# A change to a kernel

A Trainium2 kernel in raw Bass. Each change is traced through the code before it is run; then its result is given, and at the end why.

## The inputs

From the reference program:

~~~python
D_MODEL = 1024
BATCH = 1
SEQ = 256
DEPTH = 1
HEAD_DIM = 64
DIFF_HEADS = 4
DIFF_V_DIM = 2 * HEAD_DIM
DSA_HEADS = 4
DSA_LATENT = 128
DSA_V_DIM = 64
IDX_HEADS = 8
IDX_DIM = 32
DSA_TOPK_MAX = 256
MOBA_HEADS = 4
MOBA_BLOCK = 256
MOBA_TOPK_MAX = 3
N_BUCKETS = 32
MAX_DISTANCE = 128
N_BIAS_HEADS = DIFF_HEADS + DSA_HEADS + MOBA_HEADS
D_FF = 4 * D_MODEL
Q_BLOCK = 128
MOBA_Q_CHUNK = 32
EPS = 1e-6
A_Q = DIFF_HEADS * 2 * HEAD_DIM
A_K = DIFF_HEADS * 2 * HEAD_DIM
A_V = DIFF_HEADS * DIFF_V_DIM
B_Q = DSA_HEADS * DSA_LATENT
B_KV = DSA_LATENT
B_IQ = IDX_HEADS * IDX_DIM
B_IK = IDX_DIM
B_IW = IDX_HEADS
C_QKV = MOBA_HEADS * HEAD_DIM
G_COLS = 3 * D_MODEL
SPLIT_SIZES = (A_Q, A_K, A_V, B_Q, B_KV, B_IQ, B_IK, B_IW, C_QKV, C_QKV, C_QKV, G_COLS)
IN_COLS = A_Q + A_K + A_V + B_Q + B_KV + B_IQ + B_IK + B_IW + 3 * C_QKV + G_COLS
DEPTH_2 = 2
EXPAND = 2
D_MIX = EXPAND * D_MODEL
D_CONV = D_MIX // 2
D_RET = D_MIX - D_CONV
CONV_GROUPS = 8
CONV_K = 3
RET_HEADS = 8
def setup_inputs(seed=0):
    out = dict(first_inputs(seed))
    for name, value in second_inputs(seed + 1).items():
        if name != "x":
            out[name + "_2"] = value
    return out
def setup_inputs(seed=0):
    import zlib
    import numpy as np
    out = dict(_drawn_inputs(seed))
    spreads = {}
    factors = {'gate_b': 8.0, 'diff_subln': 3.589, 'dsa_kv_norm': 5.648}
    for name, (base, spread) in spreads.items():
        noise = np.random.default_rng([zlib.crc32(name.encode()), seed]).standard_normal(out[name].shape)
        drawn = base * np.exp(spread * noise) if base else spread * noise
        out[name] = __import__('jax').numpy.asarray(drawn.astype(out[name].dtype))
    for name, factor in factors.items():
        out[name] = (out[name] * factor).astype(out[name].dtype)
    return out
~~~

## The kernel

This version passes the check below. Parts that the changes do not touch are left out, as marked.

~~~python
import math
from contextlib import ExitStack
import numpy as np
import concourse.bass as bass
from concourse import mybir
F32 = mybir.dt.float32
F32R = mybir.dt.float32r
I32 = mybir.dt.int32
ALU = mybir.AluOpType
ACT = mybir.ActivationFunctionType
AX = mybir.AxisListType
P = 128
D = 1024
T = 256
# ... lines 15 to 17 left out
NH = 4
# ... lines 19 to 64 left out
class Chain:
    def __init__(self, eng, sem):
        self.eng, self.sem, self.n, self.g, self.per, self.start = eng, sem, 0, None, 0, 0
    def __call__(self, ins):
        self.n += 1
        ins.then_inc(self.sem, 1)
# ... lines 71 to 80 left out
def _build(nc, ctx, xT, weights, ada, c_row, cols, dl, relb, onehot, ident_d, flip_d, cmask_d, decay, positions, w_uv, out):
    def tile_in(stack, name, shape, dt=F32):
        return stack.enter_context(nc.sbuf_tensor(name, shape, dt))
    def keep(name, shape, dt=F32):
        return tile_in(ctx, name, shape, dt)
    def sem(name):
        return ctx.enter_context(nc.semaphore(name))
# ... lines 88 to 138 left out
    kv_r = pA("kv_r", [P, T])
    stA.close()
    gates = p1("gates", [P, 24, T])
    wuv = p1("wuv", [P, NH, HD])
    kvT = p1("kvT", [P, T])
    kv_tok = p1("kv_tok", [P, QT, P])
    o_mid = p1("o_mid", [P, T])
    bqT = p1("bqT", [P, NH, T])
    ob_hi = p1("ob_hi", [P, 2, T], F32R)
    ob_lo = p1("ob_lo", [P, 2, T], F32R)
    oc_hi = p1("oc_hi", [P, 2, T], F32R)
    oc_lo = p1("oc_lo", [P, 2, T], F32R)
    stB = ExitStack()
    pB = lambda name, shape, dt=F32: tile_in(stB, name, shape, dt)
    bias = pB("bias", [P, 12, T])
    with ExitStack() as early:
        x_sq = tile_in(early, "x_sq", [P, KC, T])
    aqT = pB("aqT", [P, 2, T])
    akT = pB("akT", [P, 2, T])
    cqT = pB("cqT", [P, 2, T])
    ckT = pB("ckT", [P, 2, T])
    score = pB("score", [P, 3 * P])
    top8 = pB("top8", [P, 8])
    cmask = pB("cmask", [P, T])
    o_raw = pB("o_raw", [P, NH, T])
    probT = pB("probT", [P, 2, 3 * P])
    o_var = pB("o_var", [P, NH, T])
    nmax = pB("nmax", [P, 16, 2])
    psum_ = pB("psum_", [P, 16, 2])
    rsum = pB("rsum", [P, 16, 2])
    lnorm = pB("lnorm", [P, 4, 2])
    stB.close()
    stC = ExitStack()
    pC = lambda name, shape, dt=F32: tile_in(stC, name, shape, dt)
# ... lines 173 to 179 stand in the diff
    ph1.close()
    st0 = ExitStack()
    p0 = lambda name, shape, dt=F32: tile_in(st0, name, shape, dt)
    p0("pad_ada", [P, 6 * D])
    ada_more = p0("ada_more", [P, 2, 2 * D])
    relb_s = p0("relb_s", [N_BUCKETS + 1, 12])
    hot = p0("hot", [N_BUCKETS + 1, 3 * P])
    p0("pad_kv", [P, P + 4])
    dlb = p0("dlb", [P, 4 * HD])
    dlp = p0("dlp", [P, 2 * HD])
    tab_s = p0("tab_s", [12, 3 * P])
    st0.close()
    ph2 = ExitStack()
    p2 = lambda name, shape, dt=F32: tile_in(ph2, name, shape, dt)
    pad3 = p2("pad3", [P, 6, D])
    h_hi = p2("h_hi", [P, 32, T], F32R)
    h_lo = p2("h_lo", [P, 32, T], F32R)
    relu_h = p2("relu_h", [P, 2, T])
    h_full = p2("h_full", [P, 2, T])
    ph2.close()
    ph3 = ExitStack()
    p3 = lambda name, shape, dt=F32: tile_in(ph3, name, shape, dt)
    dec = p3("dec", [P, RH, 3 * P])
    with ExitStack() as early:
        pos_i = tile_in(early, "pos_i", [P, T], I32)
        pos_f = tile_in(early, "pos_f", [P, T])
        ang = tile_in(early, "ang", [P, 2, T])
        turns = tile_in(early, "turns", [P, 2, T])
        part_turn = tile_in(early, "part_turn", [P, 2, T])
    mix_hi = p3("mix_hi", [P, 2 * KC, T], F32R)
    mix_lo = p3("mix_lo", [P, 2 * KC, T], F32R)
    ret = p3("ret", [P, RH, T])
    ret_sq = p3("ret_sq", [P, RH, T])
    zsil = p3("zsil", [P, RH, T])
    qr = p3("qr", [P, 2, T])
    kr = p3("kr", [P, 2, T])
    rt1 = p3("rt1", [P, T])
    rv = p3("rv", [P, 2, T])
    rt2 = p3("rt2", [P, T])
    vfr = p3("vfr", [P, 2, T])
    vtr = p3("vtr", [P, 2, QT, P])
    sdec = p3("sdec", [P, 2, 3 * P])
    th = p3("th", [P, 2, T])
    th_c = p3("th_c", [P, 2, T])
    cc = p3("cc", [P, 2, T])
    cv = p3("cv", [P, 2, T + 2])
    cy = p3("cy", [P, 2, T])
    with ExitStack() as early:
        zr = tile_in(early, "zr", [P, 2, T])
    o_out = p3("o_out", [P, KC, T])
    rows = p3("rows", [P, 3, T])
    ph3.close()
    tab_d = nc.dram_tensor("tab_scratch", [12, 3 * P], F32, kind="Internal").ap()
    mm = [ctx.enter_context(nc.psum_tensor(f"mm{i}", [P, 512], F32)) for i in range(4)]
    ps_both = ctx.enter_context(nc.psum_tensor("ps_s", [P, 2 * 512], F32))
# ... lines 235 to 240 stand in the diff
        ones_ready act_own dve_own start_act start_dve tab_done tab_evac
        x_squared stat_done var_ready rstd_ready t_ready uhi_ready ulo_ready
        iw_tr iw_ready idx_done relu_ready idx_used kv_squared kv_stat kv_var kv_rstd kvT_ready kv_tr kv_tok_ready
        s_done s_taken max_ready exp_ready p_ready t_done pt_ready o_done o_taken vt_done vt_ready
        uv_done uv_taken osq_ready ostat_done ovar_ready orstd_ready ofin_ready oah_ready oal_ready
        obh_ready
        m_ready mh_ready ml_ready sq_ready
        hh_ready hl_ready
        row_kept r1_kept nf_ready
        rot_ready rv_tr rv_ready rs_done rs_taken ro_done ret_taken retsq_ready th_ready
        rstat_done rvar_ready rrstd_ready yr_ready yrh_ready mixr_ready yc_ready ych_ready mixc_ready
        start_in ada_used och_ready sq_used root_ready diag_ready r1_ready x3_ready sq_summed y_ready x_pool x_new""".split()
    S = {n: sem(n) for n in names}
    raw_in = [S[f"raw_in{i}"] for i in range(RAW_PAIRS)]
    taken = [S[f"taken{i}"] for i in range(4)]
    ada_in = [S[f"ada_in{i}"] for i in range(4)]
    def col(name, i=0):
        return vec[:, COLS[name] + i:COLS[name] + i + 1]
    maps = []
    for h in range(NH):
        for m in range(2):
            maps.append(("a", h, m))
    maps += [("b", h, 0) for h in range(NH)] + [("c", h, 0) for h in range(NH)]
    heads = [("a", h) for h in range(NH)] + [("b", h) for h in range(NH)] + [("c", h) for h in range(NH)]
    maps_of = {r: [i for i, m in enumerate(maps) if m[:2] == heads[r]] for r in range(12)}
    s_at = {12 + 3 * r: r for r in range(12)}
    exp_at = {c + 1: r for c, r in s_at.items()}
    norm_at = {c + 2: r for c, r in s_at.items()}
    t_at = {c + 3: r for c, r in s_at.items()}
    o_at = {c + 4: r for c, r in s_at.items()}
    SUB_AT = {17 + 3 * h: h for h in range(NH)}
    UV_AT = {29 + 3 * h: h for h in range(NH)}
    VT_AT = {13 + 3 * h: 1 + h for h in range(NH)} | {25: 5, 28: 6}
    ADA_AT = [c for c in range(1, 48) if c % 6 in (1, 2, 4)]
# ... lines 275 to 358 left out
    def _(pool):
        def low(g, c):
# ... lines 361 to 372 left out
            for e in range(4):
                at = slice(e * quarter, (e + 1) * quarter)
                ins = nc.gpsimd.tensor_tensor(w_lo[:, s, at], r[:, at], hi[:, at], ALU.subtract)
            ins.then_inc(S["lo_pool"], 2 if (c == 3 or c > 4 and c % 4 == 2) else 1)
        own = Chain(pool, S["pool_own"])
# ... lines 378 to 387 left out
        def x_adds(l):
            pool.wait_ge(S["x3_ready"], KC)
            for j in range(1, KC, 2):
                pool.wait_ge(S["y_ready"], KC * l + j + 1)
                G.tensor_tensor(x[:, j, :], x[:, j, :], o_out[:, j, :], ALU.add).then_inc(S["x_pool"], 1)
# ... lines 393 to 408 left out
    def _(pe):
# ... lines 410 to 416 left out
        def unit(g, c, o, rhs_hi, rhs_lo, ready=None, parts=1, first=True, last=True, turn=(8, 2)):
# ... lines 418 to 422 left out
            for q in range(parts):
                oo = o + q
                if first and oo >= 4:
                    pe.wait_ge(taken[oo % 4], lin(g, per_o, oo // 4))
# ... lines 427 to 438 left out
        def first_units(n, c, o, ready, hi=u_hi, lo=u_lo, warm=None, behind=None):
            for q in range(n):
                pe.wait_ge(S["hi_ready"], c + q + 1)
                low_ready(None, c + q)
                if o + q >= 4:
                    pe.wait_ge(taken[(o + q) % 4], (o + q) // 4)
# ... lines 445 to 458 left out
        def keep_warm(n, o):
            if o >= 4:
                pe.wait_ge(taken[o % 4], o // 4)
# ... lines 462 to 473 left out
        def spread(n):
# ... lines 475 to 479 left out
            if n == 2:
                pe.wait_ge(S["diag_ready"], DIAGS[n] + 1)
                nc.tensor.matmul(ps_s[1][:, 0:T], ones[:, :], diag[:, 0:2, :], start=True, stop=True)\
                    .then_inc(S["r1_ready"], 1)
        def ada_columns(a):
# ... lines 485 to 487 left out
            for k in range(KC):
                i = nc.tensor.matmul(ps_t[:, 496 + j:497 + j], slot[:, D + k * P:D + (k + 1) * P], cond[:, k:k + 1],
# ... lines 490 to 503 left out
        def iw_transpose():
            pe.wait_ge(taken[C_IW % 4], 1)
# ... lines 506 to 508 left out
            for t in range(QT):
                i = nc.tensor.transpose(ps_t[:, 8 * t:8 * t + 8], iwf[:, t * P:(t + 1) * P], ident[0:8, 0:8])
            i.then_inc(S["iw_tr"], 1)
        def index_scores(n):
            t, hh = n // 4, n % 4
            if n == 0:
                ada_read(pe, 2 * KC - 1)
                pe.wait_ge(S["cond_copied"], 1)
                for c in (C_IQ, C_IQ + 1, C_IK):
                    pe.wait_ge(taken[c % 4], c // 4 + 1)
# ... lines 519 to 521 left out
            for half in range(2):
                i = nc.tensor.matmul(ps_s[n % 2][:, half * T:half * T + nk],
# ... lines 524 to 531 left out
        def kv_transpose():
            pe.wait_ge(S["kvT_ready"], 1)
            t_wait("kv_tok_ready", 1)
            for t in range(QT):
                i = nc.tensor.transpose(ps_t[:, t * P:(t + 1) * P], kvT[:, t * P:(t + 1) * P], ident[:, :])
            i.then_inc(S["kv_tr"], 1)
        vt_users = [("kv", 0)] + [("a", h) for h in range(NH)] + [("c", j) for j in range(2)]
        def v_transpose(n):
            kind, h = vt_users[n]
            c = C_A + 3 * h + 2 if kind == "a" else C_C + 3 * h + 2
            pe.wait_ge(taken[c % 4], c // 4 + 1)
            t_wait("vt_ready", n)
            for t in range(QT):
                i = nc.tensor.transpose(ps_t[:, t * P:(t + 1) * P], vf[:, n % 2, t * P:(t + 1) * P], ident[:, :])
            i.then_inc(S["vt_done"], 1)
        def q_and_k(r, m):
            kind, h = heads[r]
            if kind == "a":
                return aqT[m * HD:(m + 1) * HD, h % 2, :], akT[m * HD:(m + 1) * HD, h % 2, :]
            if kind == "b":
# ... lines 552 to 554 left out
        def scores(r):
            kind, h = heads[r]
            last_c = {"a": C_A + 3 * h + 1, "b": C_BQ + h, "c": C_C + 3 * (h // 2) + 1}[kind]
            for c in (last_c - 1, last_c):
                pe.wait_ge(taken[c % 4], c // 4 + 1)
            if r == 0:
                pe.wait_ge(S["relu_ready"], 8)
            for e, m in enumerate(maps_of[r]):
# ... lines 563 to 565 left out
                bank = ps_s[m % 2]
# ... lines 567 to 569 left out
        def prob_transpose(r):
# ... lines 571 to 573 left out
            nc.tensor.transpose(ps_t[:, 0:P], pm[:, T:T + P], flip[:, :])
            nc.tensor.transpose(ps_t[:, P:T], pm[:, 0:P], flip[:, :])
            nc.tensor.transpose(ps_t[:, T:T + P], pm[:, P:T], flip[:, :]).then_inc(S["t_done"], 1)
        def outputs(r):
            kind, h = heads[r]
# ... lines 579 to 581 left out
            if kind == "a":
                v, dst = v_tok[:, h, :, :], ps_o[:, 0:T]
            elif kind == "b":
# ... lines 585 to 591 left out
        def up_values(h):
            pe.wait_ge(S["o_taken"], NH + h + 1)
            t_wait("uv_taken", h + 1)
            dst = ps_t[HD * (h % 2):HD * (h % 2) + HD, 0:T]
# ... lines 596 to 605 left out
        def first_ready(k, t):
            if k in POOL_LO:
                pe.wait_ge(S["ulo_first"], POOL_LO.index(k) + 1)
            else:
                pe.wait_ge(S["ulo_ready"], by_dve_lo.index(k) + 1)
        uh = lambda k: u_hi[:, k, :]
        ul = lambda k: u_lo[:, k, :]
        for c in range(N_QKV + N_GATE):
            if c == 0:
                first_units(FIRST, c, c, first_ready, warm=CHUNK_WARM)
                pe.wait_ge(S["tab_in"], 2 * 16)
                nc.tensor.matmul(ps_t[0:12, 0:3 * P], relb_s[:, :], hot[:, :], start=True, stop=True)\
                    .then_inc(S["tab_done"], 1)
            elif c >= FIRST:
                unit(None, c, c, uh, ul)
            if c == 1:
                iw_transpose()
            if 4 <= c <= 11:
                index_scores(c - 4)
            if c == 5:
                kv_stat()
            if c == 9:
                kv_transpose()
            if c in VT_AT:
                v_transpose(VT_AT[c])
            if c in s_at:
                scores(s_at[c])
            if c in o_at:
                outputs(o_at[c])
            if c in t_at:
                prob_transpose(t_at[c])
            if c in UV_AT:
                up_values(UV_AT[c])
            if c in SUB_AT:
                subln_stat(SUB_AT[c])
# ... lines 641 to 647 stand in the diff
            if kind == "c":
                pe.wait_ge(S["o_taken"], 12)
            parts = 2 if kind == "a" else 4
            unit(None, U_BR + n, o, lambda k: src_hi[:, k, :], lambda k: src_lo[:, k, :], parts=parts)
            o += parts
        for j in range(KC):
            unit(None, U_WO + j, O_WO + j, lambda k: m_hi[:, k, :], lambda k: m_lo[:, k, :],
                 ready=(lambda k, t: pe.wait_ge(S["ml_ready"], k + 1)) if j == 0 else None)
        def norm_stat(n, o, two=False):
            keep_warm(WARM[0], o)
            stat(n, two)
            keep_warm(WARM[1], o)
            spread(n)
            keep_warm(WARM[2], o)
        def stat(n, two=False):
            pe.wait_ge(S["sq_used"], SQ_ADDED[n] + KC - 1)
            pe.wait_ge(S["sq_ready"], SQ_BASE[n] + KC)
            o_wait("var_ready", n + 1)
            for e in range(2 if two else 1):
                for t in range(QT):
                    col_, tok = ps_o[:, 2 * e + t:2 * e + t + 1], slice(t * P, (t + 1) * P)
                    nc.tensor.matmul(col_, acc[:, e, tok], ones[:, 0:1], start=True, stop=False)
                    i = nc.tensor.matmul(col_, sq[:, 1, e, tok], ones[:, 0:1], start=False, stop=True)
            i.then_inc(S["stat_done"], 1)
        norm_stat(1, O_F1)
        first_units(2, U_F1, O_F1, u_ready(1))
        for i in range(2, 8):
            unit(None, U_F1 + i, O_F1 + i, uh, ul)
        with pe.Fori(0, 3) as g:
            for i in range(8):
                unit(g, U_F1 + 8 + i, O_F1 + 8 + i, uh, ul)
        with pe.Fori(0, 2) as g:
            for j in range(4):
                for q in range(4):
                    if j == 0:
# ... lines 683 to 685 left out
        for l in range(LAYERS):
            uA = U_LAYER + LAYER_UNITS * l
            oA = O_LAYER + LAYER_OUTS * l
            def v_tr(g, o, H, h):
                pe.wait_ge(taken[o % 4], lin(g, 2, o // 4 + 1))
# ... lines 691 to 694 left out
                for t in range(QT):
                    n = nc.tensor.transpose(ps_t[:, t * P:(t + 1) * P], vfr[:, h % 2, t * P:(t + 1) * P], ident[:, :])
                n.then_inc(S["rv_tr"], 1)
            def ret_scores(g, H, h):
# ... lines 699 to 703 left out
                b = ps_s[h % 2]
# ... lines 705 to 722 left out
            def x_stat(j):
                pe.wait_ge(S["sq_ready"], SQ_BASE[4] + j + 1)
                for t in range(QT):
                    i = nc.tensor.matmul(ps_s[t][:, 0:1], sq[:, j % 2, j // 2 % 2, t * P:(t + 1) * P], ones[:, 0:1],
# ... lines 727 to 804 left out
    def _(act):
        own = Chain(act, S["act_own"])
        A = nc.scalar.activation
        def high(g, c):
# ... lines 809 to 814 left out
            A(w_hi[:, c % SLOTS, :], r, ACT.Copy).then_inc(S["hi_ready"], 1)
        act.wait_ge(S["c_in"], 16)
        for half in range(2):
            A(cond_b[:, 512 * half:512 * half + 512], c_b[:, 512 * half:512 * half + 512], ACT.Tanh, scale=0.5)\
                .then_inc(S["th_half"], 1)
        act.wait_ge(S["small_in"], 16)
        for e, name in enumerate(("norm_mix", "norm_mlp")):
            A(gain[:, e, :], vec[:, COLS[name]:COLS[name] + KC], ACT.Copy, scale=0.5).then_inc(S["gain_ready"], 1)
        A(cond[:, :], vec[:, COLS["c"]:COLS["c"] + KC], ACT.Tanh, scale=0.5).then_inc(S["cond_th"], 1)
# ... lines 824 to 838 left out
        for k in range(KC):
# ... lines 840 to 844 left out
            if k in POOL_LO:
                own(A(t_u[:, k % 2, :], t_u[:, k % 2, :], ACT.Identity, bias=mod[:, SHIFT1, k:k + 1]))
                A(u_hi[:, k, :], t_u[:, k % 2, :], ACT.Copy).then_inc(S["uhi_ready"], 1)
# ... lines 848 to 853 left out
        def take(c, dst, w=P):
            A(dst, mm[c % 4][0:w, 0:T], ACT.Copy).then_inc(taken[c % 4], 1)
        def take_reversed(c, dst, w=P):
            src = mm[c % 4][0:w, 0:T].rearrange("p (t q) -> p t q", t=QT)[:, :, ::-1]
            A(dst.rearrange("p (t q) -> p t q", t=QT), src, ACT.Copy).then_inc(taken[c % 4], 1)
        def qkv_evac(c):
# ... lines 860 to 865 left out
            elif c == C_KV:
                take(c, kvf[:, :])
                act.wait_ge(taken[c % 4], c // 4 + 1)
# ... lines 869 to 890 left out
        def act_iw():
            act.wait_ge(S["iw_tr"], 1)
            A(iw[:, :, :], ps_t[:, 0:16], ACT.Copy).then_inc(S["iw_ready"], 1)
        def act_relu(n):
# ... lines 895 to 899 left out
            src = ps_s[n % 2][:, :].rearrange("p (e k) -> p e k", e=2)[:, :, 0:nk]
            dst = relu_s[:, n % 2, :].rearrange("p (e k) -> p e k", e=2)[:, :, 0:nk]
            A(dst, src, ACT.Relu).then_inc(S["relu_ready"], 1)
        def act_kv_tok():
            act.wait_ge(S["kv_tr"], 1)
            A(kv_tok[:, :, :], ps_t[:, 0:T], ACT.Copy).then_inc(S["kv_tok_ready"], 1)
        def act_vt(n):
            kind, h = ("a", n - 1) if n <= NH else ("c", n - 1 - NH)
            act.wait_ge(S["vt_done"], n)
            A(v_tok[:, h, :, :] if kind == "a" else cv_tok[:, h, :, :], ps_t[:, 0:T], ACT.Copy)\
# ... lines 910 to 916 left out
        def act_pt(r):
# ... lines 918 to 920 left out
            A(probT[:, r % 2, :], ps_t[:, 0:3 * P], ACT.Copy).then_inc(S["pt_ready"], 1)
        def act_o(r):
            kind, h = heads[r]
            act.wait_ge(S["o_done"], r + 1)
            if kind == "a":
                A(o_raw[:, h, :], ps_o[:, 0:T], ACT.Copy).then_inc(S["o_taken"], 1)
                act.wait_ge(S["o_taken"], r + 1)
                A(o_var[:, h, :], o_raw[:, h, :], ACT.Square).then_inc(S["osq_ready"], 1)
            elif kind == "b":
                if h:
                    act.wait_ge(S["uv_done"], h)
                A(o_mid[:, :], ps_o[:, 0:T], ACT.Copy).then_inc(S["o_taken"], 1)
            else:
                e = h % 2
                A(oc_hi[e * HD:(e + 1) * HD, h // 2, :], ps_o[e * HD:(e + 1) * HD, 0:T], ACT.Copy)\
                    .then_inc(S["och_ready"], 1)
        def act_uv(h):
            e = h % 2
            act.wait_ge(S["uv_done"], h + 1)
            A(ob_hi[e * HD:(e + 1) * HD, h // 2, :], ps_t[e * HD:(e + 1) * HD, 0:T], ACT.Copy)\
                .then_inc(S["obh_ready"], 1)
        def act_gate(c):
            j = c - N_QKV
            A(gates[:, j, :], mm[c % 4][:, 0:T], ACT.Tanh, scale=0.5, bias=half_gb[:, j:j + 1])\
                .then_inc(taken[c % 4], 1)
        for c in range(N_QKV + N_GATE):
# ... lines 947 to 949 left out
            if c == 0:
                act.wait_ge(S["tab_done"], 1)
                A(tab_s[:, :], ps_t[0:12, 0:3 * P], ACT.Copy).then_inc(S["tab_evac"], 1)
                act.wait_ge(S["tab_evac"], 1)
                act.dma_start(tab_d, tab_s[:, :]).then_inc(S["tab_out"], 16)
            if c == 10:
                act.wait_ge(S["start_dve"], 1)
                A(lam[:, 2:4], lam[:, 0:2], ACT.Exp).then_inc(S["start_act"], 1)
            if c in LOAD_AT:
                ada_load(act, LOAD_AT[c])
            if c == 1:
                act_iw()
            if 4 <= c <= 11:
                act_relu(c - 4)
            if c == 6:
                act.wait_ge(S["kv_var"], 1)
                A(kv_r[:, :], kv_v[:, :], ACT.Sqrt).then_inc(S["kv_rstd"], 1)
            if c == 9:
                act_kv_tok()
            if c in exp_at:
                for m in maps_of[exp_at[c]]:
                    act_exp(m)
            if c in VT_AT:
                act_vt(VT_AT[c])
            if c in o_at:
                act_o(o_at[c])
            if c in t_at:
                act_pt(t_at[c])
            if c in UV_AT:
                act_uv(UV_AT[c])
            if c == ROOT_AT:
                act.wait_ge(S["ovar_ready"], NH)
                A(o_var[:, :, :], o_var[:, :, :], ACT.Sqrt).then_inc(S["orstd_ready"], 1)
            if OAH_AT <= c < OAH_AT + NH:
                h = c - OAH_AT
                act.wait_ge(S["ofin_ready"], h + 1)
                A(oa_hi[:, h, :], o_raw[:, h, :], ACT.Copy).then_inc(S["oah_ready"], 1)
        for n, (kind, q) in enumerate(BR_UNITS):
            act.wait_ge(S["unit_done"], U_BR + n + 1)
# ... lines 989 to 998 stand in the diff
                    act.wait_ge(S["sq_summed"], j - 3)
            elif n == 5 and j < 2:
                act.wait_ge(S["sq_summed"], KC - 1 + j)
            elif j != 1 and SQ_ADDED[n] + j:
                act.wait_ge(S["sq_used"], SQ_ADDED[n] + max(j - 1, 0))
            elif n > 1:
                act.wait_ge(S["stat_done"], n)
            if scale is None:
                A(sq[:, j % 2, j // 2 % 2 if n == 4 else 0, :], src, ACT.Square).then_inc(S["sq_ready"], 1)
            else:
                own(A(sq[:, j % 2, 0, :], src, ACT.Square))
                A(sq[:, j % 2, 1, :], src, ACT.Square, scale=scale).then_inc(S["sq_ready"], 1)
        for j in range(KC):
            o = O_WO + j
            act.wait_ge(S["unit_done"], U_WO + j + 1)
            high(None, U_WO + j + SLOTS)
            if j in (2, 4):
                ada_load(act, 21 + j // 2)
            act.wait_ge(taken[o % 4], o // 4 + 1)
            square_x(1, j, x[:, j, :])
        root(1)
        ada_read(act, 4 * KC - 1)
        make_u_hi(1, SHIFT2)
        def up_turn(g, base):
            for i in range(8):
                c, o, f = U_F1 + base + i, O_F1 + base + i, base + i
                act.wait_ge(S["unit_done"], lin(g, 8, c + 1))
                if f >= 2:
                    act.wait_ge(S["hl_ready"], lin(g, 8, f - 1))
                A(relu_h[:, f % 2, :], mm[o % 4][:, 0:T], ACT.Relu).then_inc(taken[o % 4], 1)
                high(g, c + SLOTS)
                act.wait_ge(taken[o % 4], lin(g, 2, o // 4 + 1))
                dst = h_hi[:, f, :] if g is None else h_hi[:, bass.ds(g * 8 + f, 1), :][:, 0, :]
                A(dst, relu_h[:, f % 2, :], ACT.Square).then_inc(S["hh_ready"], 1)
# ... lines 1033 to 1039 left out
        for j in range(KC):
            for q in range(4):
# ... lines 1042 to 1045 left out
                if c == U_F2 + SIN_AT:
                    act.wait_ge(S["trig_ready"], 1)
                    A(sinT[:, :], ang[:, 1, :], ACT.Sin).then_inc(S["start_act"], 1)
                    A(cosT[:, :], ang[:, 0, :], ACT.Sin, scale=0.5).then_inc(S["start_act"], 1)
            o = O_F2 + j
            act.wait_ge(taken[o % 4], o // 4 + 1)
            A(u_hi[:, j, :], x[:, j, :], ACT.Identity, scale=nf_pre[:, j:j + 1]).then_inc(S["uhi_ready"], 1)
            square_x(2, j, x[:, j, :], scale=col("norm_final", j))
        high(None, U_LAYER + SLOTS - 1)
        for l in range(LAYERS):
# ... lines 1056 to 1058 left out
            def a_turn(g, n0):
# ... lines 1060 to 1062 left out
                def v_copy(i, h):
                    if hb + h >= 2:
                        act.wait_ge(S["rv_tr"], lin(g, 2, hb + h - 1))
                    A(vfr[:, h, :], mm[(o0 + i) % 4][:, 0:T], ACT.Copy).then_inc(taken[(o0 + i) % 4], 1)
                def vt_copy(h):
# ... lines 1068 to 1070 left out
                    for t in range(QT):
                        r = tok_r[:, R_COL[l] + t:R_COL[l] + t + 1]
                        ins = A(vtr[:, h, t, :], ps_t[:, t * P:(t + 1) * P], ACT.Identity, scale=r)
                    ins.then_inc(S["rv_ready"], 1)
                def z_tanh(i, h):
                    act.wait_ge(taken[(o0 + i) % 4], lin(g, 2, (o0 + i) // 4 + 1))
                    A(th[:, h, :], zr[:, h, :], ACT.Tanh, scale=0.5).then_inc(S["th_ready"], 1)
                def o_copy(h):
# ... lines 1079 to 1082 left out
                    A(dst, ps_o[:, 0:T], ACT.Copy).then_inc(S["ret_taken"], 1)
# ... lines 1084 to 1103 left out
            def conv_high(g, n):
                act.wait_ge(S["yc_ready"], lin(g, 2, 8 * l + n + 1))
                dst = mix_hi[:, n, :] if g is None else mix_hi[:, bass.ds(g * 2 + n, 1), :][:, 0, :]
                A(dst, cy[:, n % 2, :], ACT.Copy, scale=0.5).then_inc(S["ych_ready"], 1)
            def b_turn(g, n0):
                c0, o0 = uA + 32 + 8 * n0, oA + 32 + 8 * n0
                for e in range(2):
                    n = 2 * n0 + e
                    for i in range(4):
# ... lines 1113 to 1115 left out
                        if i == 3:
                            act.wait_ge(taken[o % 4], lin(g, 2, o // 4 + 1))
                            A(th_c[:, e, :], zr[:, e, :], ACT.Tanh, scale=0.5).then_inc(S["th_ready"], 1)
# ... lines 1119 to 1124 left out
                        if i == 2:
                            act.wait_ge(S["yr_ready"], lin(g, 2, 8 * l + n + 1))
                            dst = mix_hi[:, KC + n, :] if g is None else mix_hi[:, bass.ds(g * 2 + KC + n, 1), :][:, 0, :]
                            A(dst, qr[:, e, :], ACT.Copy, scale=0.5).then_inc(S["yrh_ready"], 1)
# ... lines 1129 to 1132 left out
            for j in range(KC):
                for q in range(2):
                    c = uA + 64 + 2 * j + q
                    act.wait_ge(S["unit_done"], c + 1)
                    if q == 1:
                        o = oA + 64 + j
                        square_x(3 + 2 * l, j, mm[o % 4][:, 0:T])
                        A(o_out[:, j, :], mm[o % 4][:, 0:T], ACT.Identity, scale=col("post", KC * l + j))\
                            .then_inc(taken[o % 4], 1)
                    high(None, c + SLOTS)
            root(3 + 2 * l)
            if l + 1 < LAYERS:
                for j in range(KC):
                    act.wait_ge(S["x_pool" if j % 2 else "x_new"], j // 2 + 1)
                    A(u_hi[:, j, :], x[:, j, :], ACT.Identity, scale=col("pre", KC * (l + 1) + j))\
# ... lines 1148 to 1150 left out
    def _(dve):
        own = Chain(dve, S["dve_own"])
        V = nc.vector
        def low(g, c):
# ... lines 1155 to 1164 left out
            ins = V.tensor_tensor(w_lo[:, s, :], r, w_hi[:, s, :].bitcast(F32), ALU.subtract)
            if g is None and c == 4:
                ins.then_inc(S["lo_first"], 1)
            else:
                ins.then_inc(S["lo_dve"], 8 if g is None and c == 7 else 4)
        for half in range(2):
            at = slice(512 * half, 512 * half + 512)
            dve.wait_ge(S["th_half"], half + 1)
            V.scalar_tensor_tensor(ps_s[half][:, :], cond_b[:, at], 1.0, c_b[:, at], ALU.add, ALU.mult)\
                .then_inc(S["row_ready"], 1)
        dve.wait_ge(S["cond_th"], 1)
        V.scalar_tensor_tensor(cond[:, :], cond[:, :], 1.0, vec[:, COLS["c"]:COLS["c"] + KC], ALU.add, ALU.mult)\
            .then_inc(S["cond_ready"], 1)
        for e, (m, name) in enumerate(((SCALE1, "norm_mix"), (SCALE2, "norm_mlp"))):
            own(V.scalar_tensor_tensor(a_pre[:, e, :], vec[:, COLS["ada_b"] + KC * m:COLS["ada_b"] + KC * (m + 1)], 1.0,
                                       vec[:, COLS[name]:COLS[name] + KC], ALU.add, ALU.mult))
        dve.wait_ge(S["gain_ready"], 2)
        def ada_step(a):
            if a in PE_TILES:
                return
            if a < 2 * KC:
                m, j = (SCALE1, SHIFT1)[a % 2], a // 2
                row = ps_both[:, :]
# ... lines 1188 to 1200 left out
            V.tensor_tensor_reduce(out=tile, in0=tile, in1=row, scale=factor, scalar=start,
                                   op0=ALU.mult, op1=ALU.add, accum_out=dst).then_inc(S["ada_used"], 1)
# ... lines 1203 to 1205 left out
        def variance_in(n):
            if n == 0:
                dve.wait_ge(S["stat_done"], 1)
                for t in range(QT):
                    own(V.tensor_scalar(tok_v[:, t:t + 1], mm[2 + t][:, 0:1], 1.0 / D, EPS, ALU.mult, ALU.add))
            elif n == 4:
                dve.wait_ge(S["sq_summed"], KC)
                for t in range(QT):
                    own(V.tensor_scalar(tok_v[:, t:t + 1], ps_s[t][:, 0:1], 1.0 / D, EPS, ALU.mult, ALU.add))
            else:
                dve.wait_ge(S["stat_done"], n + 1 if n < 4 else n)
                own(V.tensor_scalar(tok_v[:, 0:2], ps_o[:, 0:2], 1.0 / D, EPS, ALU.mult, ALU.add))
            inverse = V.reciprocal(tok_v[:, 0:2], tok_v[:, 0:2])
            if n == 2:
                own(inverse)
                own(V.scalar_tensor_tensor(tok_v[:, 2:4], ps_o[:, 2:4], 1.0 / D, tok_v[:, 0:2], ALU.mult, ALU.mult))
                own(V.tensor_scalar(tok_v[:, 2:4], tok_v[:, 2:4], EPS, None, ALU.add))
# ... lines 1223 to 1225 left out
        def variance_out(n):
            dve.wait_ge(S["root_ready"], n + 1)
            for e in ((1, 0) if n == 2 else (0,)):
                for t in range(QT):
                    c = 2 * e + t
                    ins = V.tensor_scalar(diag[:, c, :], ident[:, :], tok_r[:, c:c + 1], None, ALU.mult)
                ins.then_inc(S["diag_ready"], 1)
        def make_u(m, scale, shift):
            r = ps_o[:, 0:T]
            def lo(k):
                dve.wait_ge(S["uhi_ready"], KC * m + k + 1)
                V.scalar_tensor_tensor(u_lo[:, k, :], t_u[:, k % 2, :], mod[:, shift, k:k + 1], u_hi[:, k, :].bitcast(F32),
                                       ALU.add, ALU.subtract).then_inc(S["ulo_ready"], 1)
# ... lines 1239 to 1243 left out
            for k in range(KC):
                slot_read(k)
                V.scalar_tensor_tensor(t_u[:, k % 2, :], x[:, k, :], scale(k), r, ALU.mult, ALU.mult)\
# ... lines 1247 to 1250 left out
        def row_lo(m, k, scale):
            dve.wait_ge(S["uhi_ready"], KC * m + k + 1)
            V.scalar_tensor_tensor(u_lo[:, k, :], x[:, k, :], scale, u_hi[:, k, :].bitcast(F32), ALU.mult, ALU.subtract)\
# ... lines 1254 to 1260 left out
        def first_lo(k):
# ... lines 1262 to 1268 left out
            V.scalar_tensor_tensor(u_lo[:, k, :], t_u[:, k % 2, :], mod[:, SHIFT1, k:k + 1], u_hi[:, k, :].bitcast(F32),
                                   ALU.add, ALU.subtract).then_inc(S["ulo_ready"], 1)
# ... lines 1271 to 1294 left out
        V.tensor_copy(cond_b[:, :], ps_both[:, :]).then_inc(S["cond_copied"], 1)
# ... lines 1296 to 1298 left out
        def lam_steps(c):
            if c == 9:
                dve.wait_ge(S["start_pool"], 2)
                V.tensor_reduce(lam[:, 0:2], dlp[:, :].rearrange("p (a d) -> p a d", a=2), AX.X, ALU.add)\
# ... lines 1303 to 1309 left out
        def idx_add(n):
# ... lines 1311 to 1317 left out
            for e in range(2):
                src = relu_s[:, n % 2, e * T:e * T + nk]
                prev = dst if (hh or e) else (cmask[:, :] if t else cmask[:, P:T])
                ins = V.scalar_tensor_tensor(dst, src, iw[:, t, hh + 4 * e:hh + 4 * e + 1], prev, ALU.mult, ALU.add)
                if e == 0:
                    own(ins)
                else:
                    ins.then_inc(S["idx_used"], 1)
# ... lines 1326 to 1330 left out
        def kv_norm_var():
            dve.wait_ge(S["kv_stat"], 1)
            own(V.tensor_scalar(kv_v[:, :], ps_o[:, 0:T], 1.0 / P, EPS, ALU.mult, ALU.add))
# ... lines 1334 to 1340 left out
        def logits(m):
            kind, h, _ = maps[m]
            r = heads.index((kind, h))
# ... lines 1344 to 1348 left out
            p, b, ps = prob[:, m % 4, :], bias[:, BIAS[kind] + h, :], ps_s[m % 2]
            own(V.scalar_tensor_tensor(p[:, 0:T], ps[:, 0:T], SCALE[kind], b, ALU.mult, ALU.add))
            V.scalar_tensor_tensor(p[:, T:T + P], ps[:, T:T + P], SCALE[kind], b[:, P:T], ALU.mult, ALU.add)\
                .then_inc(S["s_taken"], 1)
            dve.wait_ge(S["s_taken"], m + 1)
            if kind == "b":
                own(V.tensor_tensor(p, p, score[:, :], ALU.add))
            own(V.tensor_reduce(nmax[:, m, 0:1], p[:, 0:T], AX.X, ALU.max, negate=True))
            V.tensor_reduce(nmax[:, m, 1:2], p[:, T:T + P], AX.X, ALU.max, negate=True).then_inc(S["max_ready"], 1)
        def normalise(r):
# ... lines 1359 to 1373 left out
            own(V.scalar_tensor_tensor(p[:, 0:T], p0[:, 0:T], rsum[:, ms[0], 0:1], p[:, 0:T], ALU.mult, ALU.add))
            V.scalar_tensor_tensor(p[:, T:T + P], p0[:, T:T + P], rsum[:, ms[0], 1:2], p[:, T:T + P],
                                   ALU.mult, ALU.add).then_inc(S["p_ready"], 1)
        def sub_var(h):
            dve.wait_ge(S["ostat_done"], h + 1)
            own(V.tensor_scalar(o_var[:, h, :], ps_o[:, 0:T], 1.0 / P, EPS, ALU.mult, ALU.add))
# ... lines 1380 to 1386 left out
        def b_low(h):
# ... lines 1388 to 1390 left out
            V.tensor_tensor(ob_lo[s, h // 2, :], ps_t[s, 0:T], ob_hi[s, h // 2, :].bitcast(F32), ALU.subtract)\
# ... lines 1392 to 1405 left out
            if c in o_at and heads[o_at[c]][0] == "c":
                c_low(heads[o_at[c]][1])
            if c in UV_AT:
                b_low(UV_AT[c])
            if c in SUB_AT:
                sub_var(SUB_AT[c])
            if c:
                low(None, c + SLOTS)
            lam_steps(c)
            for t in TOPK_AT.get(c, []):
                topk_round(t)
            if c == 22:
                own(V.tensor_scalar(score[:, :], score[:, :], TAKEN / 2, NEG, ALU.is_gt, ALU.mult))
            if c in ADA_AT:
                ada_step(2 * KC + ADA_AT.index(c))
            if FIN_AT <= c < FIN_AT + NH:
                h = c - FIN_AT
                dve.wait_ge(S["orstd_ready"], 1)
                V.scalar_tensor_tensor(o_raw[:, h, :], o_raw[:, h, :], subln[:, 0:1], o_var[:, h, :], ALU.mult, ALU.mult)\
                    .then_inc(S["ofin_ready"], 1)
            if OAL_AT <= c < OAL_AT + NH:
                h = c - OAL_AT
                dve.wait_ge(S["oah_ready"], h + 1)
                V.tensor_tensor(oa_lo[:, h, :], o_raw[:, h, :], oa_hi[:, h, :].bitcast(F32), ALU.subtract)\
                    .then_inc(S["oal_ready"], 1)
        ada_read(dve, 5 * KC - 1)
        o = O_BR
        parts_seen = 0
        for n, (kind, q) in enumerate(BR_UNITS):
            parts = 2 if kind == "a" else 4
            for e in range(parts):
                j = parts * q + e
                if e < parts - 1:
                    parts_seen += 1
                    dve.wait_ge(S["part_done"], parts_seen)
# ... lines 1441 to 1464 stand in the diff
            w = 2 if two else 1
            if j == 0:
                ins = V.tensor_copy(acc[:, 0:w, :], sq[:, 0, 0:w, :])
            else:
                ins = V.tensor_tensor(acc[:, 0:w, :], acc[:, 0:w, :], sq[:, j % 2, 0:w, :], ALU.add)
            ins.then_inc(S["sq_used"], 1)
            dve.wait_ge(S["sq_used"], SQ_ADDED[n] + j + 1)
        for j in range(KC):
            o = O_WO + j
            dve.wait_ge(S["unit_done"], U_WO + j + 1)
            V.scalar_tensor_tensor(x[:, j, :], mm[o % 4][:, 0:T], mod[:, GATE1, j:j + 1], x[:, j, :], ALU.mult, ALU.add)\
                .then_inc(taken[o % 4], 1)
            low(None, U_WO + j + SLOTS)
            if j:
                add_square(1, j - 1)
            if j < KC - 1:
                ada_step(5 * KC + j)
        variance(1)
        dve.wait_ge(S["rstd_ready"], 2)
        make_u(1, lambda k: a_mix[:, 1, k:k + 1], SHIFT2)
        ada_step(6 * KC - 1)
        def up_turn(g, base):
            for i in range(8):
                c, o, f = U_F1 + base + i, O_F1 + base + i, base + i
                dve.wait_ge(taken[o % 4], lin(g, 2, o // 4 + 1))
                own(V.tensor_tensor(h_full[:, f % 2, :], relu_h[:, f % 2, :], relu_h[:, f % 2, :], ALU.mult))
                dve.wait_ge(S["hh_ready"], lin(g, 8, f + 1))
                sl = (lambda t: t[:, f, :]) if g is None else (lambda t: t[:, bass.ds(g * 8 + f, 1), :][:, 0, :])
                V.tensor_tensor(sl(h_lo), h_full[:, f % 2, :], sl(h_hi).bitcast(F32), ALU.subtract)\
                    .then_inc(S["hl_ready"], 1)
                low(g, c + SLOTS)
        up_turn(None, 0)
        with dve.Fori(0, 3) as g:
            own.enter(g, 8)
# ... lines 1499 to 1505 left out
        def trig(n):
# ... lines 1507 to 1511 left out
            elif n == 3:
                own(V.tensor_scalar(turns[:, :, :], ang[:, :, :], 1.0 / (2 * math.pi), big, ALU.mult, ALU.add))
# ... lines 1514 to 1523 left out
            elif n == 22:
                dve.wait_ge(S["start_act"], 3)
                own(V.tensor_tensor(cosT[:, :], cosT[:, :], cosT[:, :], ALU.mult))
                own(V.tensor_scalar(cosT[:, :], cosT[:, :], -2.0, 1.0, ALU.mult, ALU.add))
        for j in range(KC):
            for q in range(4):
                c = U_F2 + 4 * j + q
                dve.wait_ge(S["unit_done"], c + 1)
                if q == 3:
                    o = O_F2 + j
                    V.scalar_tensor_tensor(x[:, j, :], mm[o % 4][:, 0:T], mod[:, GATE2, j:j + 1], x[:, j, :],
                                           ALU.mult, ALU.add).then_inc(taken[o % 4], 1)
                    dve.wait_ge(taken[o % 4], o // 4 + 1)
# ... lines 1537 to 1546 left out
        for l in range(LAYERS):
# ... lines 1548 to 1550 left out
            def a_turn(g, n0):
                c0, o0, hb = uA + 8 * n0, oA + 8 * n0, H + 2 * n0
                def rotate(i, h, is_k):
# ... lines 1554 to 1558 left out
                    V.tensor_tensor(rt2[HD:P, :], ps[0:HD, 0:T], acc[0:HD, 1, :], ALU.mult)\
                        .then_inc(taken[(o0 + i) % 4], 1)
                    dve.wait_ge(taken[(o0 + i) % 4], lin(g, 2, (o0 + i) // 4 + 1))
                    V.tensor_tensor(dst, rt1[:, :], rt2[:, :], ALU.add).then_inc(S["rot_ready"], 1)
                    n = 2 * (hb + h) + (2 if is_k else 1)
                    dve.wait_ge(S["rot_ready"], lin(g, 4, n))
                def decayed(h):
# ... lines 1566 to 1570 left out
                    V.tensor_tensor(sdec[:, h, :], ps_s[h][:, 0:3 * P], d, ALU.mult).then_inc(S["rs_taken"], 1)
                def scaled_z(i, h):
                    V.tensor_tensor(zr[:, h, :], mm[(o0 + i) % 4][:, 0:T], rows[:, 0, :], ALU.mult)\
                        .then_inc(taken[(o0 + i) % 4], 1)
                def silu_z(h):
# ... lines 1576 to 1578 left out
                    own(V.scalar_tensor_tensor(dst, th[:, h, :], 1.0, zr[:, h, :], ALU.add, ALU.mult))
# ... lines 1580 to 1597 left out
            def head_var(g, n):
# ... lines 1599 to 1601 left out
                own(V.tensor_scalar(rv[:, :, :], ps_o[:, :].rearrange("p (a t) -> p a t", a=2), 1.0 / P, EPS, ALU.mult, ALU.add))
# ... lines 1603 to 1611 left out
            if l == 0:
                dve.wait_ge(S["r1_ready"], 1)
                V.tensor_copy(rows[:, 2, :], ps_s[1][:, 0:T]).then_inc(S["r1_kept"], 1)
# ... lines 1615 to 1627 left out
            def b_turn(g, n0):
# ... lines 1629 to 1631 left out
                for e in range(2):
# ... lines 1633 to 1636 left out
                    for i in range(4):
# ... lines 1638 to 1640 left out
                        tk, tv = taken[o % 4], lin(g, 2, o // 4 + 1)
# ... lines 1642 to 1644 left out
                        if i == 1:
                            dve.wait_ge(taken[(o - 1) % 4], lin(g, 2, (o - 1) // 4 + 1))
# ... lines 1647 to 1649 left out
                            for tap in (1, 2):
                                own(V.scalar_tensor_tensor(cy[:, e, :], cv[:, e, tap:tap + T], wcol(tap), cy[:, e, :],
                                                           ALU.mult, ALU.add))
# ... lines 1653 to 1656 left out
                        if i == 3:
# ... lines 1658 to 1663 left out
                            own(V.scalar_tensor_tensor(rt2[:, :], th_c[:, e, :], 1.0, zr[:, e, :], ALU.add, ALU.mult))
# ... lines 1665 to 1677 left out
            b_turn(None, 0)
            with dve.Fori(0, 3) as g:
                own.enter(g, 12)
                b_turn(g, 1)
                own.leave(3)
            conv_low(None, KC - 1)
            n_out = 3 + 2 * l
            for j in range(KC):
                for q in range(2):
                    c = uA + 64 + 2 * j + q
                    dve.wait_ge(S["unit_done"], c + 1)
                    if q == 0 and j:
                        add_square(n_out, j - 1)
                    if j < KC - 1 or q == 0:
                        low(None, c + SLOTS)
                if l == 0:
                    V.scalar_tensor_tensor(x[:, j, :], x[:, j, :], col("norm_final", j), rows[:, 2, :],
                                           ALU.mult, ALU.mult).then_inc(S["x3_ready"], 1)
            variance(n_out)
            low(None, uA + 79 + SLOTS)
            dve.wait_ge(S["rstd_ready"], n_out + 1)
            last = l + 1 == LAYERS
            dve.wait_ge(S["x3_ready"], KC)
            dve.wait_ge(taken[(oA + 71) % 4], (oA + 71) // 4 + 1)
            scale = lambda k: col("pre", KC * (l + 1) + k)
            for j in range(KC):
                V.tensor_tensor(o_out[:, j, :], o_out[:, j, :], ps_o[:, 0:T], ALU.mult).then_inc(S["y_ready"], 1)
                if j % 2 == 0:
                    dve.wait_ge(S["y_ready"], KC * l + j + 1)
                    V.tensor_tensor(x[:, j, :], x[:, j, :], o_out[:, j, :], ALU.add).then_inc(S["x_new"], 1)
                if not last and j >= 2:
                    row_lo(3, j - 2, scale(j - 2))
            dve.wait_ge(S["x_new"], KC // 2 * (l + 1))
            dve.wait_ge(S["x_pool"], KC // 2 * (l + 1))
            if not last:
# ... lines 1713 to 1719 stand in the diff
SPREAD_USED = {0: ("t_ready", KC), 1: ("t_ready", 2 * KC), 2: ("row_kept", 1), 3: ("y_ready", KC),
               4: ("row_kept", 2), 5: ("y_ready", 2 * KC)}
R_COL = {0: 2, 1: 0}
ZU = [0, 16]
TWO_PI_PARTS = []
_rest = 2 * math.pi
for _bits in (8, 11, 24):
    _q = 2.0 ** (math.floor(math.log2(_rest)) + 1 - _bits)
    TWO_PI_PARTS.append(math.floor(_rest / _q) * _q)
    _rest -= TWO_PI_PARTS[-1]
PI_BELOW = float(np.nextafter(np.float32(math.pi), np.float32(0)))
def _units(w, order=None):
    n = w.shape[1] // P
    return w.reshape(KC, P, n, P).transpose(2, 1, 0, 3).reshape(n, P, KC * P)
def _columns(v):
    return v.reshape(-1, P).T
def _stream(w_in, w_br_a, w_br_b, w_br_c, w_o, w_ff1, w_ff2, w_in_2, w_out_2):
    at = np.cumsum([0, 512, 512, 512, 512, 128, 256, 32, 8, 256, 256, 256, 3072])
    aq, ak, av, bq, bkv, biq, bik, biw, cq, ck, cv, gate = [w_in[:, a:b] for a, b in zip(at[:-1], at[1:])]
    parts = [_units(np.pad(biw, ((0, 0), (0, P - 8)))), _units(biq), _units(np.concatenate([bik] * 4, axis=1)),
             _units(bkv), _units(bq)]
    for h in range(NH):
        parts += [_units(m[:, h * P:(h + 1) * P]) for m in (aq, ak, av)]
    for j in range(2):
        parts += [_units(m[:, j * P:(j + 1) * P]) for m in (cq, ck, cv)]
    parts.append(_units(gate))
    for kind, q in BR_UNITS:
        w = {"a": w_br_a, "b": w_br_b, "c": w_br_c}[kind]
        k = w.shape[0] // P
        n = KC // k
        w = w[:, q * n * P:(q + 1) * n * P].reshape(k, P, n, P)
        parts.append(w.transpose(1, 2, 0, 3).reshape(1, P, KC * P))
    parts += [_units(w_o), _units(w_ff1)]
    f = [_units(w_ff2[q * D:(q + 1) * D]) for q in range(4)]
# ... lines 1754 to 1799 left out
def kernel(**inp):
# ... lines 1801 to 1824 left out
    aps = {n: nc.dram_tensor(n, v.shape, mybir.dt.from_np(v.dtype), kind="ExternalInput").ap()
           for n, v in arrays.items()}
    out = nc.dram_tensor("out", (P, KC, T), F32, kind="ExternalOutput").ap()
# ... lines 1828 to 1830 left out
~~~

## The check

Each version is built for the chip and then run in the instruction-level simulator with its race detector on. The run must end, and the outputs must be finite and agree with the reference within bounds. A version can fail by a data race, a semaphore race, a deadlock, NaN or inf, wrong values, a read of memory that it has not written, or a refusal by the build. The simulator fills memory that was never written with NaN and refuses most reads of bytes that still belong to an earlier tile.

## Change 1, to the kernel above

~~~diff
--- before.py
+++ after.py
@@ -173,7 +173,7 @@
     oa_hi = pC("oa_hi", [P, NH, T], F32R)
     oa_lo = pC("oa_lo", [P, NH, T], F32R)
     merged = pC("merged", [P, KC, T])
-    part = pC("part", [P, 2, T])
+    pC("pad_part", [P, 2, T])
     m_hi = pC("m_hi", [P, KC, T], F32R)
     m_lo = pC("m_lo", [P, KC, T], F32R)
     stC.close()
@@ -235,6 +235,8 @@
     ps_s = [ps_both[:, 512 * i:512 * (i + 1)] for i in range(2)]
     ps_t = ctx.enter_context(nc.psum_tensor("ps_t", [P, 512], F32))
     ps_o = ctx.enter_context(nc.psum_tensor("ps_o", [P, 512], F32))
+    part = ps_s[0].rearrange("p (e t) -> p e t", e=2)
+    m_sum = ps_both[:, :].rearrange("p (e t) -> p e t", e=4)[:, 2:4, :]
     names = """ident_in tab_in dl_in pos_in start_pool pool_own raw_in0 raw_in1 raw_in2 raw_in3 small_in x_in tab_out bias_in decay_in stored
         hi_ready lo_pool lo_dve lo_first unit_done part_done taken0 taken1 taken2 taken3
         ada_in0 ada_in1 ada_in2 ada_in3 c_in gain_ready cond_th th_half cond_ready ulo_first trig_ready row_ready cond_copied ada_pe shift_taken
@@ -641,7 +643,7 @@
         o = O_BR
         for n, (kind, q) in enumerate(BR_UNITS):
             src_hi, src_lo = {"a": (oa_hi, oa_lo), "b": (ob_hi, ob_lo), "c": (oc_hi, oc_lo)}[kind]
-            if n == 0:
+            if kind == "a":
                 pe.wait_ge(S["oal_ready"], NH)
             if kind == "b":
                 pe.wait_ge(S["uv_taken"], NH)
@@ -989,10 +991,10 @@
             high(None, U_BR + n + SLOTS)
             if n < 2:
                 ada_load(act, 20 + n)
-            if kind == "c":
-                for j in range(4 * q, 4 * q + 4):
+            if kind == "a":
+                for j in range(2 * q, 2 * q + 2):
                     act.wait_ge(S["m_ready"], j + 1)
-                    A(m_hi[:, j, :], merged[:, j, :], ACT.Copy, scale=0.5).then_inc(S["mh_ready"], 1)
+                    A(m_hi[:, j, :], m_sum[:, j % 2, :], ACT.Copy, scale=0.5).then_inc(S["mh_ready"], 1)
         def square_x(n, j, src, scale=None):
             if n == 4 and j >= 2:
                 if j >= 4:
@@ -1441,24 +1443,25 @@
                 else:
                     dve.wait_ge(S["unit_done"], U_BR + n + 1)
                 g_ = gates[:, {"a": 0, "b": KC, "c": 2 * KC}[kind] + j, :]
-                if kind == "a":
+                if kind == "b":
                     V.scalar_tensor_tensor(merged[:, j, :], g_, 1.0, mm[o % 4][:, 0:T], ALU.add, ALU.mult)\
                         .then_inc(taken[o % 4], 1)
+                    dve.wait_ge(taken[o % 4], o // 4 + 1)
                 else:
                     V.scalar_tensor_tensor(part[:, o % 2, :], g_, 1.0, mm[o % 4][:, 0:T], ALU.add, ALU.mult)\
                         .then_inc(taken[o % 4], 1)
                     dve.wait_ge(taken[o % 4], o // 4 + 1)
-                    ins = V.tensor_tensor(merged[:, j, :], merged[:, j, :], part[:, o % 2, :], ALU.add)
-                    if kind == "b":
-                        own(ins)
+                    if kind == "c":
+                        own(V.tensor_tensor(merged[:, j, :], merged[:, j, :], part[:, o % 2, :], ALU.add))
                     else:
-                        ins.then_inc(S["m_ready"], 1)
+                        V.tensor_tensor(m_sum[:, j % 2, :], merged[:, j, :], part[:, o % 2, :], ALU.add)\
+                            .then_inc(S["m_ready"], 1)
                 o += 1
             low(None, U_BR + n + SLOTS)
-            if kind == "c":
-                for j in range(4 * q, 4 * q + 4):
+            if kind == "a":
+                for j in range(2 * q, 2 * q + 2):
                     dve.wait_ge(S["mh_ready"], j + 1)
-                    V.scalar_tensor_tensor(m_lo[:, j, :], merged[:, j, :], 0.5, m_hi[:, j, :].bitcast(F32),
+                    V.scalar_tensor_tensor(m_lo[:, j, :], m_sum[:, j % 2, :], 0.5, m_hi[:, j, :].bitcast(F32),
                                            ALU.mult, ALU.subtract).then_inc(S["ml_ready"], 1)
         def add_square(n, j, two=False):
             dve.wait_ge(S["sq_ready"], SQ_BASE[n] + j + 1)
@@ -1713,7 +1716,7 @@
                 for j in range(KC - 2, KC):
                     row_lo(3, j, scale(j))
                 variance(n_out + 1)
-BR_UNITS = [("a", 0), ("a", 1), ("b", 0), ("a", 2), ("c", 0), ("a", 3), ("b", 1), ("c", 1)]
+BR_UNITS = [("b", 0), ("c", 0), ("a", 0), ("a", 1), ("b", 1), ("c", 1), ("a", 2), ("a", 3)]
 SQ_BASE = {1: 0, 2: KC, 3: 2 * KC, 4: 3 * KC, 5: 4 * KC}
 SQ_ADDED = {1: 0, 2: KC - 1, 3: 2 * (KC - 1), 4: 3 * (KC - 1), 5: 3 * (KC - 1)}
 DIAGS = {0: 1, 1: 2, 2: 3, 3: 5, 4: 6, 5: 7}
~~~

### Trace

1. Hunks in order.
   - SBUF `part` becomes the unused name `pad_part`, of the same size.
   - `part` becomes a view of `ps_s[0]`, the first bank of `ps_both`. `m_sum` becomes columns 512 to 1023, the second bank, as two slots of 256 fp32.
   - PE waits on `oal_ready` for every "a" unit instead of for n == 0.
   - ACT makes `m_hi` in "a" units, two j each, from `m_sum[:, j % 2, :]`.
   - DVE starts `merged` in "b", adds in "c", and writes the final sum to `m_sum` in "a". `m_lo` is made from `m_sum`.
   - `BR_UNITS` is reordered.

2. Space. `pad_part` has the old shape `[P, 2, T]`, so all later SBUF addresses are unchanged. PSUM has mm0 to mm3 (4 banks), `ps_both` (2), `ps_t` (1) and `ps_o` (1), which is 8. Only views were added.

3. Shapes. `ps_s[0]` has 512 columns, split e=2, t=256. `ps_both` has 1024 columns, split e=4, t=256, and `[:, 2:4, :]` covers columns 512 to 1023. Both views fit, and each slot lies within one bank.

4. Are the new operands legal? The Trainium skill's PSUM page allows a VectorE instruction one tensor input in PSUM, and writes of 4-byte dtypes.
   - The `part` write takes `g_` from SBUF and `mm` from PSUM.
   - The "c" add takes `merged` from SBUF and `part` from PSUM.
   - The "a" add takes the same pair and writes fp32 `m_sum`.
   - `m_lo` takes `m_sum` from PSUM and `m_hi` from SBUF.

   Each has one PSUM input. ACT reads fp32 PSUM, and GpSimd touches none of these.

5. Does the order cover each j before use?
   - ("b",0) writes merged 0..3 and ("c",0) adds to 0..3.
   - ("a",0) finishes 0,1 and ("a",1) finishes 2,3.
   - ("b",1) and ("c",1) do 4..7, then ("a",2) does 4,5 and ("a",3) does 6,7.

   `m_ready` therefore rises as j+1 from 1 to 8, and the waits `m_ready >= j + 1` match. The host weights are packed by `for kind, q in BR_UNITS`, so they follow the same list.

6. Part counts. "b" and "c" have 4 parts and "a" has 2, so the total is 4·4 + 4·2 = 24, as before. `parts_seen` rises by 3,3,1,1,3,3,1,1 to 16, and PE takes `parts` from the same kinds. At n=0, o runs O_BR..O_BR+3 on four banks. Each is freed by a `taken` increment, and every wait is `o // 4 + 1`.

7. PE source waits. Unit 0 is "b" and waits for `uv_taken` at NH. Unit 1 waits for `o_taken` at 12. Unit 2 waits for `oal_ready` at NH. DVE makes `oa_lo` inside the c loop, before its branch loop, so this wait needs nothing from a later branch unit. The bodies of `b_low` and `c_low` that raise the first two are partly left out, but those waits existed before. No cycle appears.

8. Could the earlier contents of `ps_both` be still in use? The last attention scores go there at c=45. DVE reads them in `logits`, and it is DVE that writes `part` and `m_sum` afterwards. `act_relu` readers finished at c=11, before PE could reuse the banks. The visible later PE write, `spread(2)` into `ps_s[1]`, waits for `diag_ready`, which depends on the second norm, long after.

9. Same-engine read after write.
   - "b": merged is followed by a wait on `taken`.
   - "c": `part` is followed by a wait on `taken`, and the add is wrapped in `own(...)`.
   - "a": `part` is followed by that wait, then the add reads it.
   - `m_lo` waits for `mh_ready >= j + 1`, which follows ACT's wait on `m_ready`.

   The bytes read are always complete.

10. Slot reuse. j=0 and j=2 share slot 0. DVE writes j=2 in unit 3. In unit 2 it waited for `mh_ready >= 1`, so ACT had read slot 0, and then read it itself for `m_lo`. Slot 1 is guarded likewise by `mh_ready >= 2`. No bytes are overwritten early.

11. Bytes are safe, but are banks? Both slots share one 2 KiB bank on all four quadrants. The PSUM page says two different engines on one bank × quadrant at once collide, even at disjoint columns and even read against read. The former `merged` was SBUF, so this question is new. Unit 2, ("a",0), by engine:
    - DVE: write slot 0, `m_ready` = 1; wait `unit_done`, write `part[1]`; wait `taken`; write slot 1, `m_ready` = 2; `low`; wait `mh_ready >= 1`; read slot 0; wait `mh_ready >= 2`; read slot 1.
    - ACT: wait `unit_done`, `high`; wait `m_ready >= 1`; read slot 0, `mh_ready` = 1; wait `m_ready >= 2`; read slot 1, `mh_ready` = 2.

12. First pair: ACT's read of slot 0 against DVE's write of slot 1. ACT needs only `m_ready >= 1`, and DVE's write needs only `unit_done` and its own `taken`. Nothing orders them. ACT first runs the 1024-column copy in `high`, about 1 µs, so they may often miss in time, yet no wait separates them.

13. Second pair: ACT's read of slot 1 against DVE's read of slot 0. Both become free once `mh_ready` = 1 and `m_ready` = 2. `m_ready` = 2 precedes DVE's `mh_ready` wait in DVE's program. Does `low` hold DVE back? Its selecting lines are left out. The visible increments, 1 or 2 on `lo_pool` and 4 or 8 on `lo_dve`, suggest that Pool does most units. In such a unit DVE already stands at `mh_ready >= 1` when ACT finishes slot 0, and the two reads of about 0.3 to 0.4 µs run together. The same holds for j=2,3, j=4,5 and j=6,7.

14. `part` sits in the other bank and only DVE touches it there, so it brings no conflict. The `mm` banks are each read by DVE alone in these units, after `part_done` or `unit_done`. PE is one part ahead on another bank.

15. Values. The three-term sum changes only its rounding order. The 0.5 scale is kept in both hi and lo, and the hi/lo split uses the same `m_sum`. `ml_ready` reaches 8 before `w_o` consumes all k.

16. Weighing. Counts, bytes, operand rules and weights all close. What remains is the bank holding both `m_sum` slots: ACT and DVE use it with no semaphore between slot 0's ACT read and slot 1's DVE write, nor between ACT's slot 1 read and DVE's slot 0 read. The forecast is a data race of the bank-conflict kind, first in ("a",0). The doubt is whether the detector counts disjoint columns, or read against read, as a conflict. If it does not, the version should pass.

Verdict before the run: it fails with a data race (chance of passing: 42 in 100).

### Result

The version failed with a data race.

~~~text
PsumBankConflict: PSUM bank conflict (core 0): DVE WRITE(ps_s) and the earlier Activation READ(ps_s) both use PSUM bank 5, partitions 0-31, and nothing orders them: the earlier instruction is Activation instruction #231 and engine DVE is only synchronized with Activation instructions through #226.
Prior Instruction I-7183 : ACT Activation wait:S[m_ready]>=1 out=[dt.float32r@m_hi_set:[[2048, 128], [1, 256]]] in=[dt.float32@ps_s_set+512:[[1024, 128], [1, 256]], 0, 0.5, 0] func=ActivationFunctionType.Copy  update:S[mh_ready]++1
Current Instruction I-9283 : DVE TensorTensor wait:S[taken0]>=16 out=[dt.float32@ps_s_set+768:[[1024, 128], [1, 256]]] in=[dt.float32@merged_set+256:[[2048, 128], [1, 256]], dt.float32@ps_s_set:[[1024, 128], [1, 256]]] op=AluOpType.add  update:S[m_ready]++1
~~~

## Trying a fix

Step 12 found this pair: Activation #231 reads `ps_s_set+512` under `m_ready` >= 1, while DVE's add writes `ps_s_set+768` under `taken0` >= 16. Both lie in bank 5, and DVE is synchronized only through #226. Step 13's read pair needs the same cure.

~~~diff
--- before.py
+++ after.py
@@ -994,5 +994,5 @@
             if kind == "a":
                 for j in range(2 * q, 2 * q + 2):
-                    act.wait_ge(S["m_ready"], j + 1)
+                    act.wait_ge(S["m_ready"], 2 * q + 2)
                     A(m_hi[:, j, :], m_sum[:, j % 2, :], ACT.Copy, scale=0.5).then_inc(S["mh_ready"], 1)
         def square_x(n, j, src, scale=None):
@@ -1461,5 +1461,5 @@
             if kind == "a":
                 for j in range(2 * q, 2 * q + 2):
-                    dve.wait_ge(S["mh_ready"], j + 1)
+                    dve.wait_ge(S["mh_ready"], 2 * q + 2)
                     V.scalar_tensor_tensor(m_lo[:, j, :], m_sum[:, j % 2, :], 0.5, m_hi[:, j, :].bitcast(F32),
                                            ALU.mult, ALU.subtract).then_inc(S["ml_ready"], 1)
~~~

ACT now reads bank 5 only after both DVE writes of the unit, and DVE reads it only after both ACT reads. The next pair of writes follows those DVE reads, so the engines take turns. DVE's two `m_ready` increments precede its new wait, so no cycle appears; totals stay 8. The remaining risk is a later fault that the stopped run never reached, which seems small. Chance of passing: 88 in 100.

The patched version passed the check.

The run confirms that the two waits end the report; it was not run on a chip. The edits were not tried apart, so it does not show that the `mh_ready` edit was needed for the check. This is a cure: the engines take turns on the bank, and its previous pair is finished before new writes. It gives up ACT's copying of an even j while DVE makes the odd one, and DVE's making of the even j's `m_lo` while ACT copies the odd one. No other printed place needs mending.

## Why change 1 failed

The deciding rule is the PSUM page's in the Trainium skill: two different engines must be kept apart by bank × quadrant, even at disjoint columns. In the passing kernel both engines used `merged`, which is SBUF, so waits on bytes were enough. A chip would be harmed if the two accesses overlap: the page reports `PSUM_COLLISION`, status 1004, and mostly wrong data for the reader. Whether they overlap on a chip is a matter of timing, not run.

The trace in hindsight. The forecast was right, and step 12 decided it. Step 11 is false in "write `part[1]`": the message shows j = 1 reading `ps_s_set` at offset 0, and its wait gives o = 60, so it is `part[0]`. Step 14's "PE is one part ahead" is false as a bound: the printed `taken` waits let PE run up to three parts ahead, still on another bank. Step 6's "every wait is `o // 4 + 1`" holds for DVE's waits on `taken`; PE's printed wait there is for `oo // 4`. Step 13's timing guessed at `low`'s left-out lines. Its read-against-read pair is a hazard by the PSUM page, but the message does not reach it, and the patched version orders it. The result settles that the checker counts disjoint columns for a write against a read. Read against read stays open. Step 7 partly rested on left-out bodies. Step 8 names the wrong norm: `spread(2)` waits for `diag_ready` at `DIAGS[2] + 1`, which is 4, and `variance_out` reaches 4 only with n = 2, the third norm. This is later still, so that step's conclusion stands. `spread(2)` is also not the only visible later PE write: `x_stat` has a matmul into `ps_s[t]`, which waits for `sq_ready` at `SQ_BASE[4] + j + 1`, long after the branch units too.

To carry over. When a buffer that two engines share moves from SBUF into PSUM, check its double-buffer slots by bank × quadrant. Where two slots share a bank and a quadrant, every access by one engine must be ordered by semaphores against every access by another engine, whichever slots they use and whether they read or write.
